# A change to a kernel

A Trainium2 kernel in raw Bass for eight cores. Each change is traced through the code before it is run; then its result is given, and at the end why.

## The inputs

From the reference program:

~~~python
D_MODEL = 1024
BATCH = 2
SEQ = 8192
DEPTH = 1
D_MIX = D_MODEL
CONF_WIDTH = D_MIX // 2
SCONV_WIDTH = D_MIX - CONF_WIDTH
CONF_KERNEL = 31
SCONV_KERNEL = 3
D_IN = 2 * CONF_WIDTH + 3 * SCONV_WIDTH
N_GROUPS = 4
EXPERTS_PER_GROUP = 4
N_EXPERTS = N_GROUPS * EXPERTS_PER_GROUP
TOP_K_IN_GROUP = 2
D_EXPERT = 256
D_PLE = 256
LN_EPS = 1e-5
ALPHA = (2.0 * DEPTH) ** 0.25
BETA = (8.0 * DEPTH) ** -0.25
def setup_inputs(seed: int = 0) -> dict:
    key = jax.random.key(seed)
    ks = jax.random.split(key, 32)
    f32 = jnp.float32
    nrm = lambda k, shape, s: jax.random.normal(k, shape, f32) * s
    L = DEPTH
    return {
        "x": nrm(ks[0], (BATCH, SEQ, D_MODEL), 1.0),
        "p": nrm(ks[1], (DEPTH, BATCH, SEQ, D_PLE), 1.0),
        "ln_in_g": 1.0 + nrm(ks[2], (D_MODEL,), 0.02),
        "ln_in_b": nrm(ks[3], (D_MODEL,), 0.02),
        "w_in": nrm(ks[4], (L, D_MODEL, D_IN), D_MODEL ** -0.5),
        "b_in": nrm(ks[5], (L, D_IN), 0.02),
        "conf_dw_w": nrm(ks[6], (L, CONF_KERNEL, CONF_WIDTH), CONF_KERNEL ** -0.5),
        "conf_dw_b": nrm(ks[7], (L, CONF_WIDTH), 0.02),
        "conf_ln_g": 1.0 + nrm(ks[8], (L, CONF_WIDTH), 0.02),
        "conf_ln_b": nrm(ks[9], (L, CONF_WIDTH), 0.02),
        "sc_w": nrm(ks[10], (L, SCONV_KERNEL, SCONV_WIDTH), SCONV_KERNEL ** -0.5),
        "sc_b": nrm(ks[11], (L, SCONV_WIDTH), 0.02),
        "w_out": nrm(ks[12], (L, D_MIX, D_MODEL), BETA * D_MIX ** -0.5),
        "b_out": nrm(ks[13], (L, D_MODEL), 0.02),
        "ln1_g": 1.0 + nrm(ks[14], (L, D_MODEL), 0.02),
        "ln1_b": nrm(ks[15], (L, D_MODEL), 0.02),
        "w_rg": nrm(ks[16], (L, D_MODEL, N_GROUPS), D_MODEL ** -0.5),
        "b_rg": nrm(ks[17], (L, N_GROUPS), 0.01),
        "w_re": nrm(ks[18], (L, D_MODEL, N_EXPERTS), D_MODEL ** -0.5),
        "b_re": nrm(ks[19], (L, N_EXPERTS), 0.01),
        "w_gate": nrm(ks[20], (L, N_EXPERTS, D_MODEL, D_EXPERT), D_MODEL ** -0.5),
        "w_up": nrm(ks[21], (L, N_EXPERTS, D_MODEL, D_EXPERT), D_MODEL ** -0.5),
        "w_down": nrm(ks[22], (L, N_EXPERTS, D_EXPERT, D_MODEL), BETA * D_EXPERT ** -0.5),
        "w_pg": nrm(ks[23], (L, D_MODEL, D_MODEL), D_MODEL ** -0.5),
        "b_pg": nrm(ks[24], (L, D_MODEL), 0.02),
        "w_pp": nrm(ks[25], (L, D_PLE, D_MODEL), BETA * D_PLE ** -0.5),
        "ln2_g": 1.0 + nrm(ks[26], (L, D_MODEL), 0.02),
        "ln2_b": nrm(ks[27], (L, D_MODEL), 0.02),
    }
~~~

## The kernel

This version passes the check below. Parts that the changes do not touch are left out, as marked.

~~~python
import contextlib
import numpy as np
import concourse.bass as bass
import concourse.mybir as mybir
from concourse.bass_utils import run_bass_kernel_spmd
F32 = mybir.dt.float32
I32 = mybir.dt.int32
BF16 = mybir.dt.bfloat16
AF = mybir.ActivationFunctionType
ALU = mybir.AluOpType
AX = mybir.AxisListType
NCORES = 8
SBUF0 = 16512
SBUF_SIZE = 212800
NT = 2048
HALO = 32
D = 1024
DIN = 2560
NE = 16
DE = 256
DPLE = 256
NSLOT = 128
NCLASS = 24
EPS = 1e-5
ALPHA = 2.0 ** 0.25
BIG = 1.0e30
PP_BIN = 0
PP_LNG = 20
PP_LNB = 28
PP_DWW = 36
PP_DWB = 160
PP_CLG = 164
PP_CLB = 168
PP_SCW = 172
PP_SCB = 184
PP_MASK = 188
PP_N = 189
R_LNIG, R_LNIB, R_L1G, R_L1B, R_L2G, R_L2B, R_BOUT, R_BPG, R_CDB = [i * 1024 for i in range(9)]
class SemBook:
    def __init__(self, nc, stack):
        self.nc = nc
        self.stack = stack
        self.by_name = {}
    def __call__(self, name):
        if name not in self.by_name:
            self.by_name[name] = self.nc.alloc_semaphore(name="s_" + name)
        return self.by_name[name]
class Turn:
    def __init__(self, sem):
        self.eng = None
        self.sem = sem
        self.n = 0
    def on(self, eng):
        self.eng = eng
        return self
    def step(self, ins):
        ins.then_inc(self.sem, 1)
        self.n += 1
    def sync(self):
        if self.n:
            self.eng.wait_ge(self.sem, self.n)
class Area:
    def __init__(self, nc, start, end):
        self.nc = nc
        self.at = SBUF0 + start
        self.end = SBUF0 + end
    def __call__(self, name, shape, dtype):
        size = 2 if dtype == BF16 else 4
        for n in shape[1:]:
            size *= n
        t = self.nc.alloc_sbuf_tensor_at(name, shape, dtype, offset=self.at)
        self.at += (size + 31) // 32 * 32
        assert self.at <= self.end, (name, self.at - SBUF0)
        return t
def build_nc():
    nc = bass.Bass("TRN2", target_bir_lowering=False)
    dt_in = lambda n, s: nc.dram_tensor(n, s, F32, kind="ExternalInput").ap()
# ... lines 78 to 94 left out
    out = nc.dram_tensor("out", [NT, D], F32, kind="ExternalOutput").ap()
    x1_dram = nc.dram_tensor("x1_spill", [NT, D], F32).ap()
    xh_dram = nc.dram_tensor("xh_spill", [NT + NSLOT, D], BF16).ap()
    y_dram = nc.dram_tensor("y_spill", [NT, D], F32).ap()
    flags_dram = nc.dram_tensor("flags_spill", [1, 16], I32).ap()
# ... lines 100 to 104 left out
    with contextlib.ExitStack() as st:
        sm = SemBook(nc, st)
        dve_in_order = Turn(sm("dve_in_order"))
        banks = [st.enter_context(nc.psum_tensor("pb%d" % i, [128, 512], F32)) for i in range(8)]
        def bkb(i):
            return banks[i][:].bitcast(BF16)
        keep = Area(nc, 0, 12288)
        idf = keep("idf", [128, 128], F32)
        idb = keep("idb", [128, 128], BF16)
        ones_b = keep("ones_b", [128, 128], BF16)
        pps = keep("pps", [128, PP_N], F32)
        brow_b = keep("brow_b", [1, 1024], BF16)
        brow_hl = keep("brow_hl", [33, 1024], BF16)
        mv_in = keep("mv_in", [128, 17, 2], F32)
        rs_in = keep("rs_in", [128, 17], F32)
        idx = keep("idx", [128, 28], I32)
        wts = keep("wts", [128, 28, 4], F32)
        comb = keep("comb", [128, 16, 4, 4], F32)
        scr = keep("scr", [1, 64], F32)
        idxf = keep("idxf", [128, 28], F32)
        bits = keep("bits", [128, 8], F32)
        bits_i = keep("bits_i", [128, 1], I32)
        hot_at = keep.at - SBUF0
        hot = keep("hot", [128, 4, 128], F32)
        hoto = keep("hoto", [128, 4, 128], F32)
        def ppc(c, n=1):
            return pps[:, c:c + n]
        slabs = Area(nc, 12288, 63488)
        xt4 = slabs("xt4", [128, 4, 1024], F32)
        xnT = [slabs("xnT0", [128, 8, 512], BF16)]
        wslab = [slabs("wslab%d" % i, [128, 8, 384], BF16) for i in range(3)]
        xnT.append(slabs("xnT1", [128, 8, 512], BF16))
        wob = Area(nc, 63488, 79872)("wob", [128, 8, 1024], BF16)
        wt = Area(nc, 79872, 116736)("wt", [128, 32, 16, 9, 4], BF16)
        NRES = 5
        one = Area(nc, 116736, SBUF_SIZE)
        res = [one("res%d" % i, [128, 1024], F32) for i in range(NRES)]
        taps_at = Area(nc, 79872, 92160)
        res3 = [taps_at("resb%d" % i, [128, 1024], F32) for i in range(3)]
        cvo = one("cvo", [128, 4, 512], F32)
        bc_cb = one("bc_cb", [128, 512], F32)
        catA = one("catA", [128, 4, 512], BF16)
        catS = [one("catS%d" % i, [128, 4, 512], BF16) for i in range(2)]
        bc_ag = one("bc_ag", [128, 1024], F32)
        bc_g1 = one("bc_g1", [128, 1024], F32)
        bc_b1 = one("bc_b1", [128, 1024], F32)
        xTf = one("xTf", [128, 8, 128], F32)
        sv = [one("sv%d" % i, [128, 512], F32) for i in range(3)]
        tc = one("tc", [128, 4, 128], F32)
        cv = one("cv", [128, 2, 4, 129], F32)
        cvh = one("cvh", [128, 4, 4], F32)
        xhb = [one("xhb%d" % i, [128, 1024], BF16) for i in range(2)]
        G = one("G", [128, 16, 136], BF16)
        gl = [one("gl%d" % i, [128, 4, 136], BF16) for i in range(4)]
        xnTh = one("xnTh", [128, 8, 32], BF16)
        sth = one("sth", [128, 5, 2, 6], F32)
        htmp = [one("htmp%d" % i, [128, 32], F32) for i in range(4)]
        cst4 = one("cst4", [128, 4, 6], F32)
        cmv = one("cmv", [128, 4, 2], F32)
        crs = one("crs", [128, 4], F32)
        wr_sb = one("wr_sb", [128, 8, 20], F32)
        br_sb = one("br_sb", [128, 20], F32)
        tri_b = one("tri_b", [128, 128], BF16)
        cst_sb = one("cst_sb", [128, 149], F32)
        iota = cst_sb[:, 0:128]
        slotc = cst_sb[:, 144:145]
        prio = cst_sb[:, 145:149].unsqueeze(1).to_broadcast([128, 4, 4])
        lg = [one("lg%d" % i, [128, 4, 20], F32) for i in range(2)]
        st1 = one("st1", [128, 4, 2, 6], F32)
        mv1 = one("mv1", [128, 16, 2], F32)
        rs1 = one("rs1", [128, 16], F32)
        s4 = [one("s4_%d" % i, [128, 4], F32) for i in range(12)]
        s16 = [one("s16_%d" % i, [128, 4, 4], F32) for i in range(10)]
        sel16 = one("sel16", [128, 4, 4, 4], F32)
        oh6 = one("oh6", [128, 4, 6], F32)
        oh24 = one("oh24", [128, 4, NCLASS], BF16)
        oho = one("oho", [128, 4, 4], BF16)
        carry = [one("carry%d" % i, [128, NCLASS], BF16) for i in range(5)]
        carryo = [one("carryo%d" % i, [128, 4], BF16) for i in range(5)]
        red24 = one("red24", [128, NCLASS], F32)
        red4 = one("red4", [128, 4], F32)
        rk24 = one("rk24", [128, 4, NCLASS], F32)
        val5 = one("val5", [128, 4, 5], F32)
        mvt = one("mvt", [128, 4, 28, 5], F32)
        mvo = one("mvo", [128, 4, 28, 5], F32)
        start_ = Area(nc, 116736, 116736 + NRES * 4096)
        wk = start_("wk", [128, 576], F32)
        mask32 = start_("mask32", [128, 32], F32)
        wkb = start_("wkb", [128, 576], BF16)
        tri_f = start_("tri_f", [128, 128], F32)
        zrow = start_("zrow", [128, 1024], BF16)
        xth = start_("xth", [32, 1024], F32)
        brow_f = start_("brow_f", [33, 1024], F32)
        brow_f2 = start_("brow_f2", [33, 1024], F32)
        wt_taps = wt[:].rearrange("p j r m s -> p j (r m s)")
        xcb = [xt4[:, j, :].bitcast(BF16).rearrange("p (h d) -> p h d", h=2)[:, :, 0:512] for j in range(4)]
        xcbh = xth[:, :].bitcast(BF16).rearrange("p (h d) -> p h d", h=2)[:, :, 0:512]
        two = lambda a: a.rearrange("p (h d) -> p h d", h=2)
        chunk = lambda a, dc: a[:, dc // 4, dc % 4 * 128:dc % 4 * 128 + 128]
        hs = [slice(0, 512), slice(512, 1024)]
        gmax, m1, m2_, pm, e21, gsum, gp, w1, w2, rk, ovf, rk2 = s4
        eq, ohg, dg, exg, le, oh1, oh2, ohs, wv, tmp16 = s16
        bc4 = lambda a: a[:].unsqueeze(2).to_broadcast([128, 4, 4])
        NSLOTS = 43
        def res_of(g):
            return res[g % NRES] if g < 13 else res3[g - 13]
        def at_ct(p):
            return 8 * p + 7
        def at_out(g):
            return 8 * (g // 4) + 8 + g % 4
        def at_ln1(g):
            return 8 * (g // 4) + 12 + g % 4 if g < 12 else at_out(g) + 1
        def at_xt(g):
            return at_ln1(g) + 1
        def at_logit(g):
            return at_ln1(g) + 2
        def at_top(p):
            return (19, 27, 36, 39)[p]
        def tiles_at(k, slot_of, n=16):
            return [g for g in range(n) if slot_of(g) == k]
        def nproj(sl):
            return 2 if sl < 4 else 3
        use_order = [("xh",)] + [("x", 0, dc) for dc in range(8)]
        for k in range(NSLOTS):
            tt, sl = divmod(k, 8)
            if tt < 4:
                use_order += [("pj", tt, sl, c) for c in range(nproj(sl))]
            if tt == 0:
                use_order.append(("halo", sl))
            use_order += [("ct", p, i) for p in tiles_at(k, at_ct, 4) for i in range(4)]
            use_order += [("o", g, h) for g in tiles_at(k, at_out) for h in range(2)]
            if tt < 4 and sl in (4, 5):
                use_order += [("cv", tt, 2 * (sl - 4)), ("cv", tt, 2 * (sl - 4) + 1)]
            if tt < 3 and sl == 7:
                use_order += [("x", tt + 1, dc) for dc in range(8)]
            use_order += [("lg", g) for g in tiles_at(k, at_logit)]
            use_order += [("xt", g, h) for g in tiles_at(k, at_xt) for h in range(2)]
            use_order += [("rank", p) for p in range(4) if at_top(p) + 1 == k]
            use_order += [("rank2", p) for p in range(4) if at_top(p) + 2 == k]
        use_order.append(("counts",))
        USE = {key: n for n, key in enumerate(use_order)}
        def bank_of(*key):
            return banks[USE[key] % 7]
        def free_sem(*key):
            return sm("bank_free%d" % (USE[key] % 7))
        def slab_cols(sl):
            return (sl * 256, 256) if sl < 4 else (1024 + (sl - 4) * 384, 384)
        def rows_of(dram, g, first=0):
            r0 = first + 512 * (g // 4)
            return dram[r0:r0 + 512, :].rearrange("(u q) d -> q u d", q=4)[g % 4]
        wslot = []
        for base, i0, n in ((12288, 0, 4), (79872, 4, 3), (116736, 7, 5)):
            area = Area(nc, base, base + n * 12288)
            wslot += [(area("wgu%d" % i, [128, 8, 512], BF16), area("wd%d" % i, [128, 2, D], BF16)) for i in range(i0, i0 + n)]
        gu_half = lambda e_, h: w_gu[e_, :, 8 * DE * h:8 * DE * h + 8 * DE].rearrange("p (dc f) -> p dc f", dc=4)
        def load_expert(eng, e_, part):
            wgu, wd = wslot[e_ % 12]
            if part == 0:
                eng.dma_start(out=wgu[:, 0:4, :], in_=gu_half(e_, 0)).then_inc(
                    sm("w_exp%d" % (e_ % 12)), 16)
            elif part == 1:
                eng.dma_start(out=wgu[:, 4:8, :], in_=gu_half(e_, 1)).then_inc(
                    sm("w_exp%d" % (e_ % 12)), 16)
            else:
                eng.dma_start(out=wd[:], in_=w_down[e_].rearrange("p (fc d) -> p fc d", fc=2)).then_inc(
                    sm("w_exp%d" % (e_ % 12)), 16)
        def mixer_sync(eng):
            def full(*key):
                eng.wait_ge(sm("bank_full"), USE[key] + 1)
            for q in range(4):
                eng.dma_start(out=xth[8 * q:8 * q + 8, :],
                              in_=xs[0:HALO, :].rearrange("(u q) d -> q u d", q=4)[q]).then_inc(sm("xh_in"), 16)
            for j in range(4):
                eng.dma_start(out=xt4[:, j, :], in_=rows_of(xs, j, HALO)).then_inc(sm("rows_in%d" % j), 16)
                if j == 1:
                    eng.dma_start(out=wk[:], in_=wrow).then_inc(sm("wk_in"), 16)
                    eng.dma_start(out=mask32[:], in_=mask).then_inc(sm("wk_in"), 16)
            eng.dma_start(out=idf[:], in_=ident).then_inc(sm("ident_in"), 16)
            eng.dma_start(out=pps[:], in_=pp).then_inc(sm("pps_in"), 16)
            eng.dma_start(out=bc_cb[:], in_=rows[:, R_CDB:R_CDB + 512].partition_broadcast(128)).then_inc(sm("bc_cb_in"), 16)
            for part in (0, 32):
                eng.dma_start(out=brow_f[part:part + 1, :], in_=rows[:, R_BOUT:R_BOUT + 1024]).then_inc(sm("b_const_in"), 16)
                eng.dma_start(out=brow_f2[part:part + 1, :], in_=rows[:, R_LNIB:R_LNIB + 1024]).then_inc(sm("b_const_in"), 16)
            eng.dma_start(out=tri_f[:], in_=tri).then_inc(sm("b_const_in"), 16)
            for k in range(NSLOTS):
                tt, sl = divmod(k, 8)
                if tt < 3 and sl == 0:
                    full("x", tt, 7)
                    for j in range(4):
                        eng.dma_start(out=xt4[:, j, :], in_=rows_of(xs, 4 * (tt + 1) + j, HALO)).then_inc(
                            sm("rows_in%d" % j), 16)
                if tt < 4 and sl < 4:
                    eng.wait_ge(sm("glu_done"), 4 * tt + sl + 1)
                    if tt >= 1:
                        full("cv", tt - 1, sl)
                    for r_ in range(4):
                        eng.dma_start(out=G[:, 4 * sl + r_, :], in_=gl[sl][32 * r_:32 * r_ + 32, :, :]).then_inc(
                            sm("G_in%d" % sl), 16)
                if k == 4:
                    eng.dma_start(out=bc_ag[:], in_=rows[:, R_LNIG:R_LNIG + 1024].partition_broadcast(128)).then_inc(sm("ag_in"), 16)
                    eng.dma_start(out=cst_sb[:], in_=cst).then_inc(sm("l1_const_in"), 16)
                    eng.dma_start(out=wr_sb[:], in_=w_r_v).then_inc(sm("l1_const_in"), 16)
                if k == 8:
                    eng.dma_start(out=bc_g1[:], in_=rows[:, R_L1G:R_L1G + 1024].partition_broadcast(128)).then_inc(sm("l1_const_in"), 16)
                    eng.dma_start(out=bc_b1[:], in_=rows[:, R_L1B:R_L1B + 1024].partition_broadcast(128)).then_inc(sm("l1_const_in"), 16)
                    eng.dma_start(out=br_sb[:], in_=b_r.partition_broadcast(128)).then_inc(sm("l1_const_in"), 16)
                if k == 4:
                    eng.wait_ge(sm("zrow_done"), 1)
                    eng.dma_start(out=xh_dram[NT:NT + NSLOT, :], in_=zrow[:]).then_inc(sm("zrow_out"), 16)
                for g in tiles_at(k + 3, at_out):
                    if g == 0:
                        eng.wait_ge(sm("zrow_out"), 16)
                        eng.wait_ge(sm("wt_done"), 1)
                        eng.wait_ge(sm("brow_done"), 1)
                        eng.wait_ge(sm("tri_done"), 1)
                    if g == 13:
                        full("cv", 3, 3)
                    if NRES <= g < 13:
                        eng.wait_ge(sm("x1_out%d" % (g % NRES)), 16 * (g // NRES))
                        eng.wait_ge(sm("xhb_done"), g - NRES + 1)
                        full("xt", g - NRES, 1)
                    eng.dma_start(out=res_of(g)[:], in_=rows_of(xs, g, HALO)).then_inc(sm("res_in%d" % (g % NRES)), 16)
                for g in tiles_at(k, at_ln1):
                    eng.wait_ge(sm("x1_done"), g + 1)
                    eng.dma_start(out=rows_of(x1_dram, g), in_=res_of(g)[:]).then_inc(sm("x1_out%d" % (g % NRES)), 16)
            eng.wait_ge(sm("bits_done"), 1)
            eng.dma_start(out=flags_dram[0:1, 0:1], in_=bits_i[0:1, 0:1]).then_inc(sm("flags_out"), 16)
        def mixer_tensor(eng):
            def bank(*key):
                n = USE[key]
                if n >= 7:
                    eng.wait_ge(sm("bank_free%d" % (n % 7)), n // 7)
                return banks[n % 7]
            def transposes(tt):
                for j in range(4):
                    eng.wait_ge(sm("xcb_done"), 4 * tt + j + 1)
                for dc in range(8):
                    b = bank("x", tt, dc)[:].bitcast(BF16)
                    for j in range(4):
                        i_ = eng.transpose(b[:, j * 128:(j + 1) * 128], chunk(xcb[j], dc), idb[:])
                    i_.then_inc(sm("bank_full"), 1)
            eng.wait_ge(sm("idb_done"), 1)
            eng.wait_ge(sm("xcbh_done"), 1)
            b = bank("xh")[:].bitcast(BF16)
            for dc in range(8):
                i_ = eng.transpose(b[:, dc * 32:(dc + 1) * 32], chunk(xcbh, dc), idb[0:32, 0:32])
            i_.then_inc(sm("bank_full"), 1)
            transposes(0)
            for k in range(NSLOTS):
                tt, sl = divmod(k, 8)
                if tt < 4:
                    ws = wslab[k % 3]
                    eng.wait_ge(sm("w_in%d" % (k % 3)), 16 * (k // 3 + 1))
                    for c in range(nproj(sl)):
                        b = bank("pj", tt, sl, c)
                        for dc in range(8):
                            if sl == 0 and c == 0:
                                if tt == 0:
                                    eng.wait_ge(sm("xnT_odd" if dc % 2 else "xnT_done"), dc // 2 + 1)
                                else:
                                    eng.wait_ge(sm("xnT_done"), 8 * tt - 4 + dc + 1)
                            i_ = eng.matmul(b[:, :], ws[:, dc, c * 128:(c + 1) * 128], xnT[tt % 2][:, dc, :],
                                            start=dc == 0, stop=dc == 7)
                        i_.then_inc(sm("bank_full"), 1)
                if tt == 0:
                    if sl == 0:
                        eng.wait_ge(sm("xnTh_done"), 1)
                    b = bank("halo", sl)
                    for c in range(2):
                        for dc in range(8):
                            i_ = eng.matmul(b[:, c * 32:(c + 1) * 32], ws[:, dc, c * 128:(c + 1) * 128], xnTh[:, dc, :],
                                            start=dc == 0, stop=dc == 7)
                    i_.then_inc(sm("bank_full"), 1)
                for p in tiles_at(k, at_ct, 4):
                    eng.wait_ge(sm("c_norm"), 4 * p + 4)
                    for i in range(4):
                        b = bank("ct", p, i)
                        for s in range(4):
                            i_ = eng.transpose(b[:, s * 128:(s + 1) * 128], cvo[:, s, i * 128:(i + 1) * 128], idf[:])
                        i_.then_inc(sm("bank_full"), 1)
                for g in tiles_at(k, at_out):
                    p, q = divmod(g, 4)
                    qc = slice(q * 128, (q + 1) * 128)
                    if g == 0:
                        eng.wait_ge(sm("wob_in"), 32)
                        eng.wait_ge(sm("brow_done"), 1)
                    if q == 0:
                        for i in range(4):
                            n = USE["ct", p, i]
                            eng.wait_ge(sm("bank_free%d" % (n % 7)), n // 7 + 1)
                        eng.wait_ge(sm("short_done"), 4 * p + 4)
                    for h in range(2):
                        b = bank("o", g, h)
                        for c in range(4):
                            eng.matmul(b[:, :], catS[p % 2][:, c, qc], wob[:, 4 + c, hs[h]], start=c == 0, stop=False)
                        for c in range(4):
                            eng.matmul(b[:, :], catA[:, c, qc], wob[:, c, hs[h]], start=False, stop=False)
                        eng.matmul(b[:, :], ones_b[0:33, :], brow_hl[:, hs[h]], start=False, stop=True).then_inc(
                            sm("bank_full"), 1)
                if tt < 4 and sl in (4, 5):
                    for i in (2 * (sl - 4), 2 * (sl - 4) + 1):
                        eng.wait_ge(sm("G_in%d" % i), 64 * (tt + 1))
                        if tt == 0 and i == 0:
                            eng.wait_ge(sm("wt_done"), 1)
                        b = bank("cv", tt, i)
                        for r_ in range(4):
                            for m in range(9):
                                i_ = eng.matmul(b[:, r_ * 128:(r_ + 1) * 128].rearrange("p (j s) -> p j s", s=4), G[:, 4 * i + r_, 8 - m:136 - m],
                                                wt[:, :, 4 * i + r_, m, :], start=m == 0, stop=m == 8)
                        i_.then_inc(sm("bank_full"), 1)
                if tt < 3 and sl == 7:
                    transposes(tt + 1)
                for g in tiles_at(k, at_logit):
                    n = USE["xt", g, 1]
                    eng.wait_ge(sm("bank_free%d" % (USE["xt", g, 0] % 7)), USE["xt", g, 0] // 7 + 1)
                    eng.wait_ge(sm("bank_free%d" % (n % 7)), n // 7 + 1)
                    if g == 0:
                        eng.wait_ge(sm("l1_const_in"), 80)
                    b = bank("lg", g)
                    for dc in range(8):
                        i_ = eng.matmul(b[:, 0:20], xTf[:, dc, :], wr_sb[:, dc, :], start=dc == 0, stop=dc == 7)
                    i_.then_inc(sm("bank_full"), 1)
                for g in tiles_at(k, at_xt):
                    eng.wait_ge(sm("x1_done"), g + 1)
                    for h in range(2):
                        b = bank("xt", g, h)
                        for dc in range(4):
                            i_ = eng.transpose(b[:, dc * 128:(dc + 1) * 128],
                                               res_of(g)[:, (4 * h + dc) * 128:(4 * h + dc + 1) * 128], idf[:])
                        i_.then_inc(sm("bank_full"), 1)
                for p in range(4):
                    if at_top(p) + 1 == k:
                        eng.wait_ge(sm("oh_done"), p + 1)
                        b = bank("rank", p)
                        for j in range(4):
                            o = b[:, j * NCLASS:(j + 1) * NCLASS]
                            eng.matmul(o, tri_b[:], oh24[:, j, :], start=True, stop=False)
                            for j2 in range(j):
                                eng.matmul(o, ones_b[:], oh24[:, j2, :], start=False, stop=False)
                            i_ = eng.matmul(o, ones_b[:], carry[p][:], start=False, stop=True)
                        i_.then_inc(sm("bank_full"), 1)
                    if at_top(p) + 2 == k:
                        eng.wait_ge(sm("oho_done"), p + 1)
                        b = bank("rank2", p)
                        for j in range(4):
                            o = b[:, j * 4:(j + 1) * 4]
                            eng.matmul(o, tri_b[:], oho[:, j, :], start=True, stop=False)
                            for j2 in range(j):
                                eng.matmul(o, ones_b[:], oho[:, j2, :], start=False, stop=False)
                            i_ = eng.matmul(o, ones_b[:], carryo[p][:], start=False, stop=True)
                        i_.then_inc(sm("bank_full"), 1)
                    if at_top(p) + 3 == k:
                        eng.wait_ge(sm("hoto_done"), p + 1)
                        for j in range(4):
                            eng.matmul(banks[7][:, 0:140], hot[:, j, :], mvt[:, j, :, :].rearrange("p c v -> p (c v)"),
                                       start=p == 0 and j == 0, stop=False)
                            i_ = eng.matmul(banks[7][:, 0:140], hoto[:, j, :], mvo[:, j, :, :].rearrange("p c v -> p (c v)"),
                                            start=False, stop=p == 3 and j == 3)
                        i_.then_inc(sm("table_done"), 1)
            eng.wait_ge(sm("oho_done"), 5)
            eng.matmul(bank("counts")[:, 0:4], ones_b[:], carryo[4][:], start=True, stop=True).then_inc(sm("bank_full"), 1)
        def mixer_scalar(eng):
            def full(*key):
                eng.wait_ge(sm("bank_full"), USE[key] + 1)
            def evacuate(tt):
                if tt >= 2:
                    full("pj", tt - 2, 7, 2)
                for dc in range(0, 8, 2 if tt == 0 else 1):
                    full("x", tt, dc)
                    i_ = eng.activation(xnT[tt % 2][:, dc, :], bank_of("x", tt, dc)[:].bitcast(BF16)[:, 0:512], AF.Identity,
                                        bias=ppc(PP_LNB + dc), scale=ppc(PP_LNG + dc))
                    i_.then_inc(free_sem("x", tt, dc), 1)
                    n = USE["x", tt, dc]
                    eng.wait_ge(sm("bank_free%d" % (n % 7)), n // 7 + 1)
                    eng.sem_inc(sm("xnT_done"), 1)
            eng.wait_ge(sm("xh_stats"), 1)
            eng.activation(rs_in[0:32, 16:17], mv_in[0:32, 16, 1:2], AF.Sqrt, bias=EPS, scale=1.0).then_inc(sm("xh_std"), 1)
            eng.wait_ge(sm("x_stats"), 4)
            eng.activation(rs_in[:, 0:4], mv_in[:, 0:4, 1], AF.Sqrt, bias=EPS, scale=1.0).then_inc(sm("x_std"), 1)
            eng.wait_ge(sm("pps_in"), 16)
            full("xh")
            for dc in range(8):
                i_ = eng.activation(xnTh[:, dc, :], bank_of("xh")[:].bitcast(BF16)[:, dc * 32:(dc + 1) * 32], AF.Identity,
                                    bias=ppc(PP_LNB + dc), scale=ppc(PP_LNG + dc))
            i_.then_inc(free_sem("xh"), 1)
            eng.wait_ge(free_sem("xh"), 1)
            eng.sem_inc(sm("xnTh_done"), 1)
            evacuate(0)
            for k in range(NSLOTS):
                tt, sl = divmod(k, 8)
                if tt < 4:
                    n = 8 * tt + sl
                    i = sl % 4
                    if n >= 3:
                        eng.wait_ge(sm("sv_done"), n - 2)
                    full("pj", tt, sl, 1)
                    if sl < 4:
                        eng.activation(sv[n % 3][:], bank_of("pj", tt, sl, 1)[:], AF.Sigmoid, bias=ppc(PP_BIN + 2 * i + 1),
                                       scale=1.0).then_inc(free_sem("pj", tt, sl, 1), 1)
                    else:
                        eng.activation(sv[n % 3][:], bank_of("pj", tt, sl, 1)[:], AF.Identity,
                                       bias=ppc(PP_BIN + 8 + 3 * i + 1), scale=1.0).then_inc(free_sem("pj", tt, sl, 1), 1)
                if tt == 0:
                    full("halo", sl)
                    if sl < 4:
                        if i >= 1:
                            eng.wait_ge(sm("glu_h1"), i)
                        eng.activation(htmp[0][:], bank_of("halo", sl)[:, 32:64], AF.Sigmoid, bias=ppc(PP_BIN + 2 * i + 1),
                                       scale=1.0).then_inc(sm("halo_sig"), 1)
                    else:
                        if i >= 1:
                            eng.wait_ge(sm("cv_h1"), i)
                        eng.activation(htmp[2][:], bank_of("halo", sl)[:, 32:64], AF.Identity, bias=ppc(PP_BIN + 8 + 3 * i + 1),
                                       scale=1.0).then_inc(sm("halo_v"), 1)
                for p in tiles_at(k, at_ct, 4):
                    if p >= 1:
                        full("o", 4 * p - 1, 1)
                    for i in range(4):
                        full("ct", p, i)
                        eng.activation(catA[:, i, :], bank_of("ct", p, i)[:], AF.Silu, bias=ppc(PP_CLB + i),
                                       scale=ppc(PP_CLG + i)).then_inc(free_sem("ct", p, i), 1)
                for p in tiles_at(k, at_top, 4):
                    eng.wait_ge(sm("dg_done"), p + 1)
                    eng.activation(exg[:], dg[:], AF.Exp, bias=0.0, scale=1.0).then_inc(sm("exg_done"), 1)
                    eng.wait_ge(sm("e21_in"), p + 1)
                    eng.activation(e21[:], e21[:], AF.Exp, bias=0.0, scale=1.0).then_inc(sm("e21_done"), 1)
                if sl == 4 and 1 <= tt <= 3:
                    g0 = 4 * (tt - 1)
                    eng.wait_ge(sm("mv1_done"), g0 + 4)
                    eng.activation(rs1[:, g0:g0 + 4], mv1[:, g0:g0 + 4, 1], AF.Sqrt, bias=EPS, scale=1.0).then_inc(sm("std1_done"), 4)
                for g in tiles_at(k, at_out):
                    if g >= 12:
                        eng.wait_ge(sm("mv1_done"), g + 1)
                        eng.activation(rs1[:, g:g + 1], mv1[:, g, 1:2], AF.Sqrt, bias=EPS, scale=1.0).then_inc(sm("std1_done"), 1)
                if sl == 5 and tt < 3:
                    g0 = 4 * (tt + 1)
                    eng.wait_ge(sm("x_stats"), g0 + 4)
                    eng.activation(rs_in[:, g0:g0 + 4], mv_in[:, g0:g0 + 4, 1], AF.Sqrt, bias=EPS, scale=1.0).then_inc(sm("x_std"), 1)
                if sl == 6 and tt < 4:
                    eng.wait_ge(sm("c_mv"), 4 * (tt + 1))
                    if tt >= 1:
                        eng.wait_ge(sm("c_norm"), 4 * tt)
                    eng.activation(crs[:], cmv[:, :, 1], AF.Sqrt, bias=EPS, scale=1.0).then_inc(sm("c_std"), 1)
                if sl == 7 and tt < 3:
                    evacuate(tt + 1)
                for g in tiles_at(k, at_xt):
                    if g >= 1:
                        full("lg", g - 1)
                    for h in range(2):
                        full("xt", g, h)
                        eng.copy(xTf[:, 4 * h:4 * h + 4, :], bank_of("xt", g, h)[:].rearrange("p (c t) -> p c t", c=4)).then_inc(
                            free_sem("xt", g, h), 1)
                    eng.wait_ge(sm("x1_done"), g + 1)
                    if g >= 2:
                        eng.wait_ge(sm("xh_out%d" % (g % 2)), 16 * (g // 2))
                    eng.copy(xhb[g % 2][:], res_of(g)[:]).then_inc(sm("xhb_done"), 1)
                    eng.wait_ge(sm("xhb_done"), g + 1)
                    eng.dma_start(out=rows_of(xh_dram, g), in_=xhb[g % 2][:]).then_inc(sm("xh_out%d" % (g % 2)), 16)
        def mixer_vector(eng):
            own = dve_in_order.on(eng)
            def seq(ins):
                own.step(ins)
                own.sync()
            def full(*key):
                eng.wait_ge(sm("bank_full"), USE[key] + 1)
            def freed(*key):
                n = USE[key]
                eng.wait_ge(sm("bank_free%d" % (n % 7)), n // 7 + 1)
            def x_stats(tt, j):
                g = tt * 4 + j
                eng.wait_ge(sm("rows_in%d" % j), 16 * (tt + 1))
                eng.bn_stats(sth[:, j, 0, :], xt4[:, j, 0:512])
                seq(eng.bn_stats(sth[:, j, 1, :], xt4[:, j, 512:1024]))
                eng.bn_aggr(mv_in[:, g, :], sth[:, j, :, :]).then_inc(sm("x_stats"), 1)
            def x_norm(tt):
                g0 = tt * 4
                eng.wait_ge(sm("x_std"), tt + 1)
                seq(eng.reciprocal(rs_in[:, g0:g0 + 4], rs_in[:, g0:g0 + 4]))
                for j in range(4):
                    g = g0 + j
                    eng.tensor_scalar(xcb[j], two(xt4[:, j, :]), mv_in[:, g, 0:1], rs_in[:, g:g + 1],
                                      ALU.subtract, ALU.mult).then_inc(sm("xcb_done"), 1)
            def taps(o, cv_, w, t_):
                return eng.scalar_tensor_tensor(o, cv_, ppc(w), t_, ALU.mult, ALU.add)
            quad = lambda a: a.rearrange("p (q u) -> p q u", q=4)
            eng.wait_ge(sm("xh_in"), 64)
            eng.bn_stats(sth[0:32, 4, 0, :], xth[:, 0:512])
            seq(eng.bn_stats(sth[0:32, 4, 1, :], xth[:, 512:1024]))
            eng.bn_aggr(mv_in[0:32, 16, :], sth[0:32, 4, :, :]).then_inc(sm("xh_stats"), 1)
            for j in range(4):
                x_stats(0, j)
            eng.wait_ge(sm("ident_in"), 16)
            eng.tensor_copy(idb[:], idf[:]).then_inc(sm("idb_done"), 1)
            eng.wait_ge(sm("xh_std"), 1)
            seq(eng.reciprocal(rs_in[0:32, 16:17], rs_in[0:32, 16:17]))
            eng.tensor_scalar(xcbh, two(xth[:, :]), mv_in[0:32, 16, 0:1], rs_in[0:32, 16:17], ALU.subtract,
                              ALU.mult).then_inc(sm("xcbh_done"), 1)
            x_norm(0)
            for dc in range(1, 8, 2):
                full("x", 0, dc)
                if dc == 1:
                    eng.wait_ge(sm("pps_in"), 16)
                eng.tensor_scalar(xnT[0][:, dc, :], bank_of("x", 0, dc)[:].bitcast(BF16)[:, 0:512], ppc(PP_LNG + dc),
                                  ppc(PP_LNB + dc), ALU.mult, ALU.add).then_inc(free_sem("x", 0, dc), 1)
                freed("x", 0, dc)
                eng.sem_inc(sm("xnT_odd"), 1)
            eng.memset(ones_b[:], 1.0)
            eng.wait_ge(sm("wk_in"), 32)
            seq(eng.tensor_copy(wkb[:], wk[:]))
            for j in range(32):
                i_ = eng.tensor_scalar(wt_taps[:, j, :], wkb[:], mask32[:, j:j + 1], None, ALU.mult)
            i_.then_inc(sm("wt_done"), 1)
            eng.wait_ge(sm("zeros_done"), 1)
            for k in range(NSLOTS):
                tt, sl = divmod(k, 8)
                for g in tiles_at(k - 1, at_logit):
                    full("lg", g)
                    own.step(eng.tensor_tensor(lg[(g // 4) % 2][:, g % 4, :], bank_of("lg", g)[:, 0:20], br_sb[:], ALU.add))
                    own.sync()
                    eng.sem_inc(free_sem("lg", g), 1)
                for p in tiles_at(k, at_ct, 4):
                    eng.wait_ge(sm("c_std"), p + 1)
                    seq(eng.reciprocal(crs[:], crs[:]))
                    for s in range(4):
                        eng.tensor_scalar(cvo[:, s, :], cvo[:, s, :], cmv[:, s, 0:1], crs[:, s:s + 1], ALU.subtract,
                                          ALU.mult).then_inc(sm("c_norm"), 1)
                if tt < 4 and sl < 4:
                    i = sl
                    freed("pj", tt, sl, 1)
                    if tt >= 1:
                        eng.wait_ge(sm("G_in%d" % i), 64 * tt)
                        seq(eng.tensor_copy(gl[i][:, :, 0:8], gl[i][:, :, 128:136]))
                    full("pj", tt, sl, 0)
                    eng.scalar_tensor_tensor(gl[i][:, :, 8:136], quad(bank_of("pj", tt, sl, 0)[:]), ppc(PP_BIN + 2 * i),
                                             quad(sv[k % 3][:]), ALU.add, ALU.mult).then_inc(free_sem("pj", tt, sl, 0), 1)
                    freed("pj", tt, sl, 0)
                    eng.sem_inc(sm("sv_done"), 1)
                    if tt > 0:
                        eng.sem_inc(sm("glu_done"), 1)
                    else:
                        eng.wait_ge(sm("halo_sig"), i + 1)
                        eng.scalar_tensor_tensor(htmp[1][:], bank_of("halo", sl)[:, 0:32], ppc(PP_BIN + 2 * i), htmp[0][:],
                                                 ALU.add, ALU.mult).then_inc(free_sem("halo", sl), 1)
                        freed("halo", sl)
                        eng.sem_inc(sm("glu_h1"), 1)
                        eng.tensor_scalar(gl[i][:, :, 0:8], quad(htmp[1][:]), ppc(PP_MASK), None, ALU.mult,
                                          ALU.bypass).then_inc(sm("glu_done"), 1)
                        eng.wait_ge(sm("glu_done"), i + 1)
                if tt < 4 and sl >= 4:
                    i = sl - 4
                    n = 4 * tt + i
                    cb_ = PP_BIN + 8 + 3 * i
                    w0 = PP_SCW + i * 3
                    freed("pj", tt, sl, 1)
                    full("pj", tt, sl, 0)
                    eng.scalar_tensor_tensor(cv[:, i % 2, :, 1:129], quad(bank_of("pj", tt, sl, 0)[:]), ppc(cb_),
                                             quad(sv[k % 3][:]), ALU.add, ALU.mult).then_inc(free_sem("pj", tt, sl, 0), 1)
                    freed("pj", tt, sl, 0)
                    eng.sem_inc(sm("sv_done"), 1)
                    if tt == 0:
                        eng.wait_ge(sm("halo_v"), i + 1)
                        eng.scalar_tensor_tensor(htmp[3][:], bank_of("halo", sl)[:, 0:32], ppc(cb_), htmp[2][:], ALU.add,
                                                 ALU.mult).then_inc(free_sem("halo", sl), 1)
                        freed("halo", sl)
                        eng.sem_inc(sm("cv_h1"), 1)
                        seq(eng.tensor_scalar(cvh[:, i, :], quad(htmp[3][:])[:, :, 7], ppc(PP_MASK), None, ALU.mult,
                                              ALU.bypass))
                    own.step(eng.tensor_copy(cv[:, i % 2, :, 0], cvh[:, i, :]))
                    seq(eng.tensor_scalar(tc[:], cv[:, i % 2, :, 1:129], ppc(w0 + 2), ppc(PP_SCB + i), ALU.mult, ALU.add))
                    taps(tc[:, 1:4, :], cv[:, i % 2, 0:3, 1:129], w0 + 1, tc[:, 1:4, :])
                    seq(taps(tc[:, 0, :], cv[:, i % 2, 3, 0:128], w0 + 1, tc[:, 0, :]))
                    taps(tc[:, 2:4, :], cv[:, i % 2, 0:2, 1:129], w0, tc[:, 2:4, :])
                    seq(taps(tc[:, 0:2, :], cv[:, i % 2, 2:4, 0:128], w0, tc[:, 0:2, :]))
                    if tt < 3:
# ... lines 679 to 853 left out
            def full(*key):
                eng.wait_ge(sm("bank_full"), USE[key] + 1)
            def load_slab(s):
                c0, ncol = slab_cols(s % 8)
                if s >= 3:
                    b_ = s - 3
                    full("pj", b_ // 8, b_ % 8, nproj(b_ % 8) - 1)
                    if b_ < 8:
                        full("halo", b_)
                eng.dma_start(out=wslab[s % 3][:, :, 0:ncol], in_=w_in_v[:, :, c0:c0 + ncol]).then_inc(
                    sm("w_in%d" % (s % 3)), 16)
# ... lines 865 to 910 left out
        NYB = 3
# ... lines 912 to 914 left out
        PAIRS = [(a, b) for a in range(4) for b in range(a + 1, 4)]
        def expert_of(u):
            return 4 * (u // 12) + PAIRS[(u // 2) % 6][u % 2]
        def y_banks(i):
            return banks[4 + 2 * (i % 2)], banks[5 + 2 * (i % 2)]
        OV_PE, OV_ACT, OV_DVE = 13, 6, 9
        FB_PE, FB_ACT, FB_DVE = 49, 18, 33
        def load_flags(eng, name):
            eng.wait_ge(sm("flags_out"), 16)
            r = eng.alloc_register("fl_" + name)
            eng.reg_load(r, flags_dram[0:1, 0:1])
            return eng.snap(r)
        def experts_tensor(eng):
            def x_tr(i):
                eng.wait_ge(sm("xg_in%d" % (i % 4)), 16 * (i // 4 + 1))
                if i >= 1:
                    eng.wait_ge(sm("xT_done"), i)
                for dc in range(8):
                    i_ = eng.transpose(bkb(0)[:, dc * 128:(dc + 1) * 128], xg[i % 4][:, dc * 128:(dc + 1) * 128], idb[:])
                i_.then_inc(sm("xg_tr"), 1)
            def gate_up(u):
                e_ = expert_of(u)
                eng.wait_ge(sm("w_exp%d" % (e_ % 12)), 48 * (e_ // 12 + 1))
                eng.wait_ge(sm("xT_done"), u // 2 + 1)
                if u >= 2:
                    eng.wait_ge(sm("hid_done"), u - 1)
                if u >= 12 and u % 12 < 2:
                    eng.wait_ge(sm("ov_dve"), OV_DVE * (u // 12))
                for dc in range(8):
                    i_ = eng.matmul(banks[1 + u % 2][:, :], xT[(u // 2) % 2][:, dc, :], wslot[e_ % 12][0][:, dc, :],
                                    start=dc == 0, stop=dc == 7)
                i_.then_inc(sm("gu_done"), 1)
            def h_tr(u):
                eng.wait_ge(sm("hid_done"), u + 1)
                if u >= 1:
                    eng.wait_ge(sm("hT_done"), u)
                for fc in range(2):
                    i_ = eng.transpose(bkb(3)[:, fc * 128:(fc + 1) * 128], hid[u % 2][:, fc * 128:(fc + 1) * 128], idb[:])
                i_.then_inc(sm("h_tr"), 1)
# ... lines 954 to 970 left out
                def ov_gate_up(k):
                    e_ = 4 * g + k
                    if k >= 2:
                        eng.wait_ge(sm("ov_dve"), OV_DVE * g + 2 * (k - 2) + 1)
                    for dc in range(8):
                        i_ = eng.matmul(banks[1 + k % 2][:, :], xTo[:, dc, :], wslot[e_ % 12][0][:, dc, :], start=dc == 0, stop=dc == 7)
                    i_.then_inc(sm("ov_pe"), 1)
# ... lines 978 to 1066 left out
            def x_copy(i):
                eng.wait_ge(sm("xg_tr"), i + 1)
                if i >= 2:
                    eng.wait_ge(sm("gu_done"), 2 * i - 2)
                eng.copy(xT[i % 2][:], bkb(0).rearrange("p (c t) -> p c t", c=8)).then_inc(sm("xT_done"), 1)
            def y_copy(i):
                eng.wait_ge(sm("down_done"), 2 * i + 2)
                if i >= NYB:
                    eng.wait_ge(sm("y_out%d" % (i % NYB)), 16 * (i // NYB))
                eng.copy(yb[i % NYB][:, 0:512], y_banks(i)[0][:]).then_inc(sm("y0_done"), 1)
# ... lines 1077 to 1131 left out
            def h_copy(u):
                eng.wait_ge(sm("h_tr"), u + 1)
                if u >= 2:
                    eng.wait_ge(sm("down_done"), u - 1)
                eng.tensor_copy(hT[u % 2][:], bkb(3)[:, 0:256].rearrange("p (c t) -> p c t", c=2)).then_inc(sm("hT_done"), 1)
            def y_copy(i):
                eng.wait_ge(sm("down_done"), 2 * i + 2)
                if i >= NYB:
                    eng.wait_ge(sm("y_out%d" % (i % NYB)), 16 * (i // NYB))
                eng.tensor_copy(yb[i % NYB][:, 512:1024], y_banks(i)[1][:]).then_inc(sm("y1_done"), 1)
# ... lines 1142 to 1199 left out
            def gather(i):
                if i >= 4:
                    eng.wait_ge(sm("xg_tr"), i - 3)
                eng.indirect_dma_start(out=xg[i % 4][:, :], out_offset=None, in_=xh_dram[:, :],
                                       in_offset=bass.IndirectOffsetOnAxis(ap=idx[:, i:i + 1], axis=0)).then_inc(
                                           sm("xg_in%d" % (i % 4)), 16)
            def gather_over(g):
                if g >= 1:
                    eng.wait_ge(sm("ov_pe"), OV_PE * g)
                eng.indirect_dma_start(out=xgo[:, :], out_offset=None, in_=xh_dram[:, :],
                                       in_offset=bass.IndirectOffsetOnAxis(ap=idx[:, 24 + g:25 + g], axis=0)).then_inc(
                                           sm("xgo_in"), 16)
            def scatter(i):
                eng.wait_ge(sm("y0_done"), i + 1)
                eng.wait_ge(sm("y1_done"), i + 1)
                eng.indirect_dma_start(out=y_dram[:, :], out_offset=bass.IndirectOffsetOnAxis(ap=idx[:, i:i + 1], axis=0),
                                       in_=yb[i % NYB][:, :], in_offset=None, bounds_check=NT - 1,
                                       oob_is_err=False).then_inc(sm("y_out%d" % (i % NYB)), 16)
            def scatter_over(g):
                eng.wait_ge(sm("ov_act"), OV_ACT * (g + 1))
                eng.wait_ge(sm("ov_dve"), OV_DVE * (g + 1))
                eng.indirect_dma_start(out=y_dram[:, :],
                                       out_offset=bass.IndirectOffsetOnAxis(ap=idx[:, 24 + g:25 + g], axis=0),
                                       in_=ybo[:, :], in_offset=None, bounds_check=NT - 1, oob_is_err=False).then_inc(sm("yo_out"), 16)
            def weights(i):
                lots = [2, 2] + [2, 1] * 4 + [1, 2, 2, 2, 2, 2, 2]
                first = sum(lots[:i])
                for n in range(first, min(first + (lots[i] if i < 17 else 0), 27)):
                    e_ = (4, 8, 9, 10, 11, 12, 13, 14, 15)[n // 3]
                    if e_ == 12 and n % 3 == 0:
                        eng.wait_ge(sm("down_done"), 12)
                        eng.wait_ge(sm("ov_pe"), OV_PE)
                    load_expert(eng, e_, n % 3)
# ... lines 1233 to 1270 left out
                def load_again(n):
                    e_ = n % 16
                    wgu, wd = wslot[n % 2]
                    if n >= 2:
                        eng.wait_ge(sm("fb_pe"), FB_PE * ((n - 2) // 16) + 3 * ((n - 2) % 16) + 4)
                    eng.dma_start(out=wgu[:, 0:4, :], in_=gu_half(e_, 0)).then_inc(
                        sm("fb_w%d" % (n % 2)), 16)
                    eng.dma_start(out=wgu[:, 4:8, :], in_=gu_half(e_, 1)).then_inc(
                        sm("fb_w%d" % (n % 2)), 16)
                    eng.dma_start(out=wd[:], in_=w_down[e_].rearrange("p (fc d) -> p fc d", fc=2)).then_inc(
                        sm("fb_w%d" % (n % 2)), 16)
# ... lines 1282 to 1300 left out
        NPP = 12
# ... lines 1302 to 1318 left out
        TURNS = 16 + 13
        def tile_of(turn, late_):
            g = turn - late_
            return g if 0 <= g < 16 else None
        R_, RB, TR, RT, MM, GP, SUM, NM, SQ, OB = 1, 2, 3, 4, 5, 6, 6, 7, 8, 12
        def pp_bank(u):
            return banks[u % 6] if u < 2 * NPP else banks[4 + u % 2]
# ... lines 1326 to 1347 left out
        def last_gpsimd(eng):
            for g in range(4):
                eng.wait_ge(sm("ob_done"), g + 1)
                eng.dma_start(out=out[g * 128:(g + 1) * 128, :], in_=yr[g][:, :]).then_inc(sm("out_done%d" % g), 16)
            for g in range(4):
                eng.wait_ge(sm("out_done%d" % g), 16)
# ... lines 1354 to 1509 left out
            def _(eng):
                mixer_sync(eng)
                last_sync(eng)
            @block.tensor
            def _(eng):
                mixer_tensor(eng)
                experts_tensor(eng)
                last_tensor(eng)
            @block.scalar
            def _(eng):
                mixer_scalar(eng)
                experts_scalar(eng)
                last_scalar(eng)
            @block.vector
            def _(eng):
                mixer_vector(eng)
                experts_vector(eng)
                last_vector(eng)
            @block.gpsimd
            def _(eng):
                mixer_gpsimd(eng)
                experts_gpsimd(eng)
                last_gpsimd(eng)
    return nc
_NC_CACHE = {}
# ... lines 1535 to 1606 left out
def kernel(**inputs):
    if "nc" not in _NC_CACHE:
        _NC_CACHE["nc"] = build_nc()
    nc = _NC_CACHE["nc"]
    maps = _prep_inputs(inputs)
    res = run_bass_kernel_spmd(nc, maps, core_ids=list(range(NCORES)))
    outs = [np.asarray(r["out"], dtype=np.float32) for r in res.results]
    full = np.stack(outs, axis=0).reshape(2, 4 * NT, D)
    return full
~~~

## The check

Each version is built for the chip and then run in the instruction-level simulator with its race detector on. The run must end, and the outputs must be finite and agree with the reference within bounds. A version can fail by a data race, a semaphore race, a deadlock, NaN or inf, wrong values, a read of memory that it has not written, or a refusal by the build. The simulator fills memory that was never written with NaN and refuses most reads of bytes that still belong to an earlier tile.

## Change 1, to the kernel above

~~~diff
--- before.py
+++ after.py
@@ -235,7 +235,7 @@
             use_order += [("o", g, h) for g in tiles_at(k, at_out) for h in range(2)]
             if tt < 4 and sl in (4, 5):
                 use_order += [("cv", tt, 2 * (sl - 4)), ("cv", tt, 2 * (sl - 4) + 1)]
-            if tt < 3 and sl == 7:
+            if tt < 3 and sl == 6:
                 use_order += [("x", tt + 1, dc) for dc in range(8)]
             use_order += [("lg", g) for g in tiles_at(k, at_logit)]
             use_order += [("xt", g, h) for g in tiles_at(k, at_xt) for h in range(2)]
@@ -412,7 +412,7 @@
                                 i_ = eng.matmul(b[:, r_ * 128:(r_ + 1) * 128].rearrange("p (j s) -> p j s", s=4), G[:, 4 * i + r_, 8 - m:136 - m],
                                                 wt[:, :, 4 * i + r_, m, :], start=m == 0, stop=m == 8)
                         i_.then_inc(sm("bank_full"), 1)
-                if tt < 3 and sl == 7:
+                if tt < 3 and sl == 6:
                     transposes(tt + 1)
                 for g in tiles_at(k, at_logit):
                     n = USE["xt", g, 1]
~~~

### Trace

1. The diff, hunk by hunk.
 - Hunk 1, `use_order`: the eight keys `("x", tt + 1, dc)` move from the block for `sl == 7` to the block for `sl == 6`, for tt = 0, 1, 2. This renumbers `USE`, and so the banks (`USE % 7`) and the `bank_full` / `bank_free*` targets that follow.
 - Hunk 2, `mixer_tensor`: `transposes(tt + 1)` moves to `sl == 6`. It reads `xcb` (a view of `xt4`), waits on `xcb_done`, and writes PSUM banks.
 - Untouched: `evacuate(tt + 1)` in `mixer_scalar`, still under `if sl == 7 and tt < 3`.

2. Hunk 1, numbers for tt = 0. `xh` is 0 and `("x",0,dc)` are 1 to 8. Slots k = 0 to 3 take two pj and a halo each, so 9 to 20. k = 4 takes pj 21-23, halo 24, cv 25-26. k = 5 takes 27-29, 30, 31-32. k = 6 takes pj 33-35, halo 36, and now x(1,0..7) = 37 to 44. k = 7 takes pj(0,7,0..2) = 45 to 47, halo 48, then ct(0,0..3) = 49 to 52. `at_ct(0)` is 7 and `at_out(0)` is 8, so no other use falls inside k = 6.

3. Does the tensor queue issue in the order of the table? At k = 6 it runs pj, halo, no ct, no out, no cv (`sl in (4, 5)`), then `transposes(1)`; at k = 7 it runs pj, halo and ct. This matches the renumbering, so each `bank_full` increment still stands for its key. That suspicion closes: the two hunks agree with each other.

4. Hunk 2, the inputs. `transposes(1)` waits `xcb_done` for 5 to 8. Those increments come from `x_norm(1)`, whose call in the slot loop is among the left-out vector lines. Its `x_std` wait is met by the scalar engine at `sl == 5`, before this point. Where the vector engine calls it cannot be read; no finding is taken from it. The best case is that all four tiles are ready.

5. Hunk 2, the banks. Eight transposes groups share seven rotating banks. `bank` says `if n >= 7: eng.wait_ge(sm("bank_free%d" % (n % 7)), n // 7)`.
 - First trip, x(1,0): n = 37, bank 2, waits `bank_free2` >= 5, meaning that use 30 (halo 5) has been freed, which the vector engine does at k = 5.
 - Middle trip, x(1,3): n = 40, bank 5, waits `bank_free5` >= 5, for use 33, pj(0,6,0), freed by the vector engine at k = 6.
 - x(1,6): n = 43, bank 1, waits for use 36, halo 6, freed by the vector engine after `halo_v`, which the scalar engine issues at k = 6.
 - Last trip, x(1,7): n = 44, bank 2, waits `bank_free2` >= 6, so use 37, x(1,0), must have been freed.

6. Who frees x(1,0)? `evacuate(1)` does, with step 1 over all eight dc: `i_.then_inc(free_sem("x", tt, dc), 1)`. The scalar program reaches it at k = 7, after `full("pj", tt, sl, 1)` at the top of that same slot. With tt = 0, sl = 7, that is `bank_full` >= 46 + 1 = 47.

7. Can `bank_full` reach 47? Only the tensor engine increments it in the printed code, once per use, in program order. Stalled before x(1,7), it has posted uses 0 to 43, a value of 44. Use 46 comes in k = 7, behind `transposes(1)`. So the tensor queue waits for the scalar engine to free bank 2, and the scalar queue waits for pj(0,7,1), which sits behind the stalled tensor queue. The cycle closes, whatever the timing of the other engines. Both waits are ordinary queue waits and neither queue skips ahead: the Trainium skill describes TensorE's reordering as pulling weight loads ahead only, with matmuls kept in program order.

8. Could another engine free x(1,0) in time? The printed vector code that frees x banks is `for dc in range(1, 8, 2)`, for tt = 0 only. A second increment for tt = 1 would also over-count beside the scalar's eight. So no.

9. Would step 4's unknown change this? If `x_norm(1)` were called only after the vector engine's pj waits at k = 7, the stall would come at x(1,0) on `xcb_done`, a cycle of the same kind. Either way k = 6 of tt = 0 is never finished.

10. Other places. The `xt4` reload at `sl == 0` still waits `full("x", tt, 7)`, and the first such reload, for tt = 0, is before the stall. The overwrite of `xnT` in `evacuate(1)` is never reached, so no early race arises from it.

11. Weighing: bookkeeping of bank numbers is consistent, and no unordered access is seen before the stall. The cycle between the transpose of dc 7 and the scalar engine's wait on pj(0,7,1) is certain on every schedule and is met in the first row of slots. The forecast is a deadlock.

Verdict before the run: it deadlocks (chance of passing: 2 in 100).

### Result

The version deadlocked.

~~~text
DeadlockException: Deadlock detected!
simulate(): machine quiescent with 5 timeline(s) still parked — deadlock:
  Core 0: PE waits for ACT, ACT waits for PE.
  The program has branches, so an instruction said to be still to come may never run.
  Core 0: PE is stuck at I-1095 (EventSemaphore, just before kernel.py:344): s_bank_free2 (Sem151) is 5 and must be >= 6. ACT I-10134 (Activation, kernel.py:524) would add 1, but comes 10 instructions after I-10124, where ACT is stuck; 29 more instructions would add to it.
  Core 0: ACT is stuck at I-10124 (EventSemaphore, just before kernel.py:505): s_bank_full (Sem111) is 44 and must be >= 47. PE I-1099 (Matmult, kernel.py:344) would add 1, but comes 4 instructions after I-1095, where PE is stuck; 197 more instructions would add to it.
  Core 0: PL is stuck at I-16046 (EventSemaphore, just before kernel.py:863): s_bank_full (Sem111) is 44 and must be >= 48. PE I-1099 (Matmult, kernel.py:344) would add 1, but comes 4 instructions after I-1095, where PE is stuck; 197 more instructions would add to it.
  Core 0: DVE is stuck at I-12465 (EventSemaphore, just before kernel.py:660): s_bank_free4 (Sem156) is 5 and must be >= 7. ACT I-10125 (Activation, kernel.py:505) would add 1, but comes 1 instruction after I-10124, where ACT is stuck; 28 more instructions would add to it.
  Core 0: SP is stuck at I-318 (EventSemaphore, just before kernel.py:294): s_bank_full (Sem111) is 44 and must be >= 45. PE I-1099 (Matmult, kernel.py:344) would add 1, but comes 4 instructions after I-1095, where PE is stuck; 197 more instructions would add to it.
~~~

## Trying a fix

Step 7 found this cycle. PE's `s_bank_free2` 5 of 6 is x(1,7), use 44, awaiting the freeing of use 37; ACT's `s_bank_full` 44 of 47 is pj(0,7,1). The repair must drain these banks before slot 7's pj wait, so `evacuate(tt + 1)` joins slot 6.

~~~diff
--- before.py
+++ after.py
@@ -546,5 +546,5 @@
                         eng.wait_ge(sm("c_norm"), 4 * tt)
                     eng.activation(crs[:], cmv[:, :, 1], AF.Sqrt, bias=EPS, scale=1.0).then_inc(sm("c_std"), 1)
-                if sl == 7 and tt < 3:
+                if sl == 6 and tt < 3:
                     evacuate(tt + 1)
                 for g in tiles_at(k, at_xt):
~~~

ACT now frees x(1,0) before it asks for pj(0,7,1), so PE can place x(1,7). The `c_mv` wait now precedes `evacuate`, but ACT already passed it in the failing run. `xnT` keeps its `full("pj", tt - 2, 7, 2)` guard, and `xt` and `lg` still follow x on both queues. The remaining risk is a left-out vector line that orders slots 14 or 22 differently, which seems small. Chance of passing: 92 in 100.

The patched version passed the check.

The run confirms the move; the patch, not run on a chip, cures the fault and keeps the earlier transposes. It gives up evacuating after ACT's slot 7 pj wait. "must drain these banks" is too broad: use 46 needs only uses 37 to 39 freed. "now precedes": the `c_mv` wait always did, and the failing run passed it only for tt = 0.

## Why change 1 failed

The rule comes from the code: the release of a rotating bank must be reachable in its queue without anything that its producer issues only after its own wait for that release. The passing kernel held both calls at `sl == 7`, with PE's pj uses of that slot ahead of the transposes. A chip would hang too (not run): these are ordinary semaphore waits, and the Trainium skill's page "Debugging Trainium Hangs" lists unsatisfiable waits as a cause.

The trace in hindsight. The forecast of a deadlock was right, and steps 5 to 7 decided it; the message prints the values they derived. Step 4 left the call of `x_norm(1)` open because its vector lines are left out; PE reaching `bank_full` 44 shows that `xcb_done` was met, so the alternative stall of step 9 did not occur. Step 8 ruled out another releaser from printed vector lines; `bank_free2` standing at 5 with the machine quiescent shows that nothing had freed x(1,0). The adder that the message names, I-10134 at kernel.py:524, is not that release: it is the `catA` activation of ct(0,2), use 51, also on bank 2, which ACT would reach before `evacuate(1)` in the failing version. The patched version passed with `evacuate` moved to the slot of the transposes.

To carry over. When a producer's block moves to an earlier slot in one engine's program, check that the engine freeing its rotating banks reaches each release before any wait on work that the producer can issue only after that release. Do this above all where the block uses more banks than rotate, here eight against seven.
